# A change to a kernel

A Trainium2 kernel in Tile for eight cores. Each change is traced through the code before it is run; then its result is given, and at the end why.

## The reference

~~~python
import functools
import jax, jax.numpy as jnp
from jax import lax
import numpy as np
D_MODEL = 1024
BATCH = 1
SEQ = 256
DEPTH = 2
N_MIXERS = 2
N_SUB = 3
EPS = 1e-6
HG_KDIM = 128
HG_HEADS = D_MODEL // HG_KDIM
HG_VDIM = D_MODEL // HG_HEADS
HG_F = HG_HEADS * HG_KDIM
HG_CHUNK = 64
GM_FFN = 6 * D_MODEL
GM_HALF = GM_FFN // 2
GM_GROUPS = 8
GM_GDIM = GM_HALF // GM_GROUPS
GM_CHUNK = 128
D_FF = ((8 * D_MODEL // 3 + 127) // 128) * 128
N_HGRN = (DEPTH + 1) // 2
N_GMLP = DEPTH // 2
kernel_name = "hybrid_hgrn2_gmlp_macaron_adaln"
def rms_norm(h, g):
    hf = h.astype(jnp.float32)
    y = hf * lax.rsqrt(jnp.mean(hf * hf, axis=-1, keepdims=True) + EPS)
    return (y * g.astype(jnp.float32)).astype(h.dtype)
def layer_norm(h, g, b):
    hf = h.astype(jnp.float32)
    mu = jnp.mean(hf, axis=-1, keepdims=True)
    d = hf - mu
    y = d * lax.rsqrt(jnp.mean(d * d, axis=-1, keepdims=True) + EPS)
    return (y * g.astype(jnp.float32) + b.astype(jnp.float32)).astype(h.dtype)
def swiglu(h, w_in, w_out):
    a, b = jnp.split(h @ w_in, 2, axis=-1)
    return (jax.nn.silu(a) * b) @ w_out
def hgrn2_mix(h, w_in, w_out, out_norm, lb):
    B, S, _ = h.shape
    f32 = jnp.float32
    proj = h @ w_in
    q, f, i, g = jnp.split(proj, [HG_F, 2 * HG_F, 2 * HG_F + D_MODEL], axis=-1)
    q = jax.nn.silu(q.astype(f32))
    fx = f.astype(f32)
    log_f = jnp.logaddexp(jnp.log(lb), jnp.log1p(-lb) + jax.nn.log_sigmoid(fx))
    k = (1.0 - lb) * jax.nn.sigmoid(-fx)
    nc = S // HG_CHUNK
    def to_chunks(t, d):
        return t.reshape(B, nc, HG_CHUNK, HG_HEADS, d).transpose(1, 0, 3, 2, 4)
    qc = to_chunks(q, HG_KDIM)
    kc = to_chunks(k, HG_KDIM)
    vc = to_chunks(i.astype(f32), HG_VDIM)
    bc = jnp.cumsum(to_chunks(log_f, HG_KDIM), axis=3)
    causal = jnp.tril(jnp.ones((HG_CHUNK, HG_CHUNK), bool))[:, :, None]
    def step(state, inp):
        qb, kb, vb, bb = inp
        o_inter = jnp.einsum('bhtk,bhkv->bhtv', qb * jnp.exp(bb), state)
        diff = bb[:, :, :, None, :] - bb[:, :, None, :, :]
        decay = jnp.exp(jnp.where(causal, diff, -jnp.inf))
        scores = jnp.einsum('bhtk,bhtsk,bhsk->bhts', qb, decay, kb)
        o_intra = jnp.einsum('bhts,bhsv->bhtv', scores, vb)
        b_last = bb[:, :, -1:, :]
        k_dec = kb * jnp.exp(b_last - bb)
        new_state = state * jnp.exp(b_last[:, :, 0, :, None]) + jnp.einsum('bhsk,bhsv->bhkv', k_dec, vb)
        return new_state, o_inter + o_intra
    state0 = jnp.zeros((B, HG_HEADS, HG_KDIM, HG_VDIM), f32)
    _, o = lax.scan(step, state0, (qc, kc, vc, bc))
    o = o.transpose(1, 0, 3, 2, 4).reshape(B, S, HG_HEADS, HG_VDIM)
    gate = jax.nn.silu(g.astype(f32)).reshape(B, S, HG_HEADS, HG_VDIM)
    o = rms_norm(o, out_norm) * gate
    return o.reshape(B, S, D_MODEL).astype(h.dtype) @ w_out
def gmlp_mix(h, w_in, b_in, ln_g, ln_b, w_s, b_s, w_out):
    B, S, _ = h.shape
    z = jax.nn.gelu(h @ w_in + b_in)
    u, v = jnp.split(z, 2, axis=-1)
    v = layer_norm(v, ln_g, ln_b)
    nc = S // GM_CHUNK
    vc = v.reshape(B, nc, GM_CHUNK, GM_GROUPS, GM_GDIM)
    ws = w_s * jnp.tril(jnp.ones((GM_CHUNK, GM_CHUNK), w_s.dtype))[None]
    vm = jnp.einsum('gts,bnsgc->bntgc', ws, vc) + b_s.T[None, None, :, :, None]
    return (u * vm.reshape(B, S, GM_HALF)) @ w_out
def sublayer(x, fn, pre_g, post_g, shift, scale, gate, res_w):
    h = rms_norm(x, pre_g) * (1.0 + scale) + shift
    return x + res_w * gate * rms_norm(fn(h), post_g)
def setup_float32(seed: int = 0) -> dict:
    key = jax.random.key(0)
    ks = jax.random.split(key, 24)
    f32 = jnp.float32
    def nrm(k, shape, s):
        return s * jax.random.normal(k, shape, f32)
    return {
        "x": nrm(ks[0], (BATCH, SEQ, D_MODEL), 1.0),
        "c": nrm(ks[1], (BATCH, D_MODEL), 1.0),
        "ada_w": nrm(ks[2], (DEPTH, D_MODEL, 3 * N_SUB * D_MODEL), 0.5 * D_MODEL ** -0.5),
        "ada_b": nrm(ks[3], (DEPTH, 3 * N_SUB * D_MODEL), 0.02),
        "norm_pre": 1.0 + nrm(ks[4], (DEPTH, N_SUB, D_MODEL), 0.02),
        "norm_post": 1.0 + nrm(ks[5], (DEPTH, N_SUB, D_MODEL), 0.02),
        "ffn_w_in": nrm(ks[6], (DEPTH, 2, D_MODEL, 2 * D_FF), D_MODEL ** -0.5),
        "ffn_w_out": nrm(ks[7], (DEPTH, 2, D_FF, D_MODEL), D_FF ** -0.5),
        "hg_w_in": nrm(ks[8], (N_HGRN, D_MODEL, 2 * HG_F + 2 * D_MODEL), D_MODEL ** -0.5),
        "hg_w_out": nrm(ks[9], (N_HGRN, D_MODEL, D_MODEL), D_MODEL ** -0.5),
        "hg_out_norm": 1.0 + nrm(ks[10], (N_HGRN, HG_VDIM), 0.02),
        "hg_lb": nrm(ks[11], (DEPTH + 1, HG_F), 0.1),
        "gm_w_in": nrm(ks[12], (N_GMLP, D_MODEL, GM_FFN), D_MODEL ** -0.5),
        "gm_b_in": nrm(ks[13], (N_GMLP, GM_FFN), 0.02),
        "gm_ln_g": 1.0 + nrm(ks[14], (N_GMLP, GM_HALF), 0.02),
        "gm_ln_b": nrm(ks[15], (N_GMLP, GM_HALF), 0.02),
        "gm_w_s": nrm(ks[16], (N_GMLP, GM_GROUPS, GM_CHUNK, GM_CHUNK), GM_CHUNK ** -0.5),
        "gm_b_s": 1.0 + nrm(ks[17], (N_GMLP, GM_GROUPS, GM_CHUNK), 0.02),
        "gm_w_out": nrm(ks[18], (N_GMLP, GM_HALF, D_MODEL), GM_HALF ** -0.5),
    }
def reference_float32(x, c, ada_w, ada_b, norm_pre, norm_post, ffn_w_in, ffn_w_out,
              hg_w_in, hg_w_out, hg_out_norm, hg_lb,
              gm_w_in, gm_b_in, gm_ln_g, gm_ln_b, gm_w_s, gm_b_s, gm_w_out):
    B = x.shape[0]
    lb_all = jnp.cumsum(jax.nn.softmax(hg_lb.astype(jnp.float32), axis=0), axis=0)
    cond = jax.nn.silu(c)
    for i in range(DEPTH):
        mod = (cond @ ada_w[i] + ada_b[i]).reshape(B, 3 * N_SUB, D_MODEL)[:, :, None, :]
        j = i // N_MIXERS
        if i % N_MIXERS == 0:
            mixer = functools.partial(hgrn2_mix, w_in=hg_w_in[j], w_out=hg_w_out[j],
                                      out_norm=hg_out_norm[j], lb=lb_all[i])
        else:
            mixer = functools.partial(gmlp_mix, w_in=gm_w_in[j], b_in=gm_b_in[j], ln_g=gm_ln_g[j],
                                      ln_b=gm_ln_b[j], w_s=gm_w_s[j], b_s=gm_b_s[j], w_out=gm_w_out[j])
        fns = (functools.partial(swiglu, w_in=ffn_w_in[i, 0], w_out=ffn_w_out[i, 0]),
               mixer,
               functools.partial(swiglu, w_in=ffn_w_in[i, 1], w_out=ffn_w_out[i, 1]))
        res_ws = (0.5, 1.0, 0.5)
        for s in range(N_SUB):
            x = sublayer(x, fns[s], norm_pre[i, s], norm_post[i, s],
                         mod[:, 3 * s], mod[:, 3 * s + 1], mod[:, 3 * s + 2], res_ws[s])
    return x
_drawn_inputs = setup_float32
def setup_float32(seed=0):
    import zlib
    import numpy as np
    out = dict(_drawn_inputs(seed))
    spreads = {}
    factors = {'norm_pre': 4.254,
     'norm_post': 5.616,
     'hg_out_norm': 7.929,
     'hg_lb': 8.0,
     'gm_b_in': 8.0,
     'gm_ln_g': 8.0,
     'gm_ln_b': 8.0,
     'gm_b_s': 8.0}
    for name, (base, spread) in spreads.items():
        noise = np.random.default_rng([zlib.crc32(name.encode()), seed]).standard_normal(out[name].shape)
        drawn = base * np.exp(spread * noise) if base else spread * noise
        out[name] = __import__('jax').numpy.asarray(drawn.astype(out[name].dtype))
    for name, factor in factors.items():
        out[name] = (out[name] * factor).astype(out[name].dtype)
    return out
def setup_inputs():
    return {k: jnp.asarray(v).astype(jnp.bfloat16) for k, v in setup_float32(0).items()}
def reference(**inputs):
    out = reference_float32(**{k: v.astype(jnp.float32) for k, v in inputs.items()})
    return jax.tree.map(lambda v: v.astype(jnp.bfloat16), out)
~~~

## The kernel

This version passes the check below. Parts that the changes do not touch are left out, as marked.

~~~python
import ml_dtypes
import numpy as np
import concourse.bass as bass
from concourse import mybir
BF = mybir.dt.bfloat16
F32 = mybir.dt.float32
I32 = mybir.dt.int32
ACTF = mybir.ActivationFunctionType
OP = mybir.AluOpType
AX = mybir.AxisListType
ALL = ("core_a", "core_b", "hbm")
EPS = 1e-6
RSQRT_MAGIC = float(0x5F3759DF)
NCH = 8
FF = 352
KT = (128, 128, 96)
GC = 384
BIG = 2.0 ** 62
WINDOW = 3
FREE = 14
def input_shard_spec():
    return {
# ... lines 23 to 33 left out
def _tables():
# ... lines 35 to 37 left out
    G = np.zeros((n, 9, n), np.float32)
    M = np.zeros((n, 8, n), np.float32)
    for l in range(7):
        L = 2 << l
# ... lines 42 to 54 left out
def kernel(tc, ins, outs):
# ... lines 56 to 59 left out
    E = mybir.EngineType
    pe, act, dve, pool, sp = nc.tensor, nc.scalar, nc.vector, nc.gpsimd, nc.sync
# ... lines 62 to 67 left out
    ):
        a2a = [[xp.tile([128, 8, 128], BF, name=f"a2a{s}{h}") for h in range(2)] for s in range(6)]
        agb = [[xp.tile([128, 8, NCH, 16], BF, name=f"ag{s}{h}") for h in range(2)] for s in range(6)]
        modb = [xp.tile([128, 8, 24], F32, name=f"mod{i}") for i in range(6)]
        ag0 = [xp.tile([128, 8, NCH, 16], BF, name=f"agx{h}") for h in range(2)]
        lnst = [xp.tile([128, 8, 3], F32, name=f"lnst{h}") for h in range(2)]
# ... lines 74 to 78 left out
        ):
            sems = list(cc.sems)
            last = [None]
            def mm(*a, **k):
                last[0] = pe.matmul(*a, **k)
            def tr(*a, **k):
                last[0] = pe.transpose(*a, **k)
            def send(dst, src, **pat):
                sem = sems.pop()
                inc = cc.remote_dma_broadcast_einops(dst, src, remote_sem=sem, **pat)
                cc.wait_inc(sem, inc, acquire=[dst])
            flow = []
            queue = []
            def bulk(dst, src):
# ... lines 93 to 96 left out
                if len(flow) >= WINDOW and len(flow) > FREE:
                    tc.add_manual_dep(d.ins, flow[-WINDOW].ins.name, mybir.DependencyInfo(
                        mybir.DependencyClass.Sync, mybir.DependencyReason.DATA), reason="load window")
                if gate[0] is not None:
                    tc.add_manual_dep(d.ins, gate[0].ins.name, mybir.DependencyInfo(
# ... lines 102 to 106 left out
            def pump(n):
                for dst, src in queue[:n]:
                    d = sp.dma_start(out=dst, in_=src)
                    tc.add_manual_dep(d.ins, last[0].ins.name, mybir.DependencyInfo(
                        mybir.DependencyClass.Sync, mybir.DependencyReason.DATA), reason="load pace")
                del queue[:n]
            ada = {}
            def load_ada(i, eng=None):
                ada[i] = wp.tile([128, 3072], BF, name=f"ada{i}", tag="ada", bufs=3)
                src = ins["ada_w"][i // 3, :, (i % 3) * 3072:(i % 3 + 1) * 3072]
                if eng is not None:
                    eng.dma_start(out=ada[i][:], in_=src)
                else:
                    for k in range(4):
                        bulk(ada[i][:, k * 768:(k + 1) * 768], src[:, k * 768:(k + 1) * 768])
            load_ada(0, act)
            c_sb = cp.tile([128, 1], BF, name="c_sb")
            sp.dma_start(out=c_sb[:], in_=ins["c"][0].rearrange("(p o) -> p o", o=1))
            tab = cp.tile([128, 384 + 17 * 128], BF, name="tab")
            sp.dma_start(out=tab[:, 0:384], in_=tab_d[:, 0:384])
            xo = cp.tile([128, 2, 128], BF, name="xo")
            for h in range(2):
                sp.dma_start(out=xo[:, h, :], in_=x[0, bass.ds(pid * 16 + h * 128, 16), :].rearrange("t (c d) -> (t c) d", d=128))
            prm = cp.tile([96, 128], BF, name="prm")
            sp.dma_start(out=prm[0:48, :], in_=ins["norm_pre"].rearrange("l s (c d) -> (l s c) d", d=128))
            sp.dma_start(out=prm[48:96, :], in_=ins["norm_post"].rearrange("l s (c d) -> (l s c) d", d=128))
            adab = [cp.tile([72, 128], BF, name=f"adab{l}") for l in range(2)]
            sp.dma_start(out=adab[0][:], in_=ins["ada_b"][0].rearrange("(c d) -> c d", d=128))
            lbn = cp.tile([128, 3, 128], BF, name="lbn")
# ... lines 136 to 138 left out
            def load_ffn(i):
                l, j = i // 2, i % 2
                wi = wp.tile([128, NCH, 2, FF], BF, name=f"wi{i}", tag="wi", bufs=2)
# ... lines 142 to 151 left out
            def load_out(i):
                l, j = i // 2, i % 2
                wo = wp.tile([128, 3, 1024], BF, name=f"wo{i}", tag="wo", bufs=2)
                for k in range(3):
                    for q in range(2):
                        bulk(wo[0:KT[k], k, q * 512:(q + 1) * 512], ins["ffn_w_out"][l, j, k * 128:k * 128 + KT[k], q * 512:(q + 1) * 512])
                w_out[i] = wo
# ... lines 159 to 163 left out
            onesV = cp.tile([128, 128], BF, name="onesV")
            dve.memset(onesV[:], 1.0 / 128)
            ones1 = cp.tile([128, 128], BF, name="ones1")
            dve.memset(ones1[:], 1.0)
            epsc = cp.tile([128, 1], F32, name="epsc")
            dve.memset(epsc[:], EPS)
            nhalf = cp.tile([128, 1], F32, name="nhalf")
            dve.memset(nhalf[:], -0.5)
            def act_tables(name):
                act.preload_act_table_set(name)
            SILU, LN_EXP, GELU = "silu_and_others", "natural_log_exp_and_others", "gelu_apprx_tanh_and_others"
            identf = cp.tile([128, 128], F32, name="identf")
            statf = cp.tile([128, 128], F32, name="statf")
            act_tables(LN_EXP)
            ce = cp.tile([128, 1], F32, name="ce")
# ... lines 179 to 181 left out
            cond = cp.tile([128, 1], BF, name="cond")
# ... lines 183 to 185 left out
            def warm(dst, n):
                for _ in range(n):
                    mm(dst, ident, ident, start=True, stop=True)
            def idle(q, n):
                warm(pp.tile([128, 128], F32, name="ps_w", tag=f"y{q}")[:], n)
            def ada_mm(i):
                ps = pp.tile([128, 24], F32, name="ps_ada", tag="st")
                for j in range(24):
                    mm(ps[:, j:j + 1], ada[i][:, j * 128:(j + 1) * 128], cond[:], start=True, stop=True)
                sb = wk.tile([128, 24], F32, name="ada_sb")
                act.copy(sb[:], ps[:])
                send(modb[i][:], sb[:], repeat="R p f -> S p R f")
            def rows_to_cols(src, rows, name, tag="st"):
                ps = pp.tile([128, rows], BF, name="ps_rt", tag=tag)
                tr(ps[:], src, tab[0:rows, 0:rows])
                sb = cp.tile([128, rows], F32, name=name)
                dve.tensor_copy(sb[:], ps[:])
                return sb
            coefs = {}
            def mods_dve(i):
                eng = dve if i == 0 else pool
                red = wk.tile([128, 24], F32, name="mods_r")
                dve.tensor_reduce(red[:], modb[i][:].rearrange("p r j -> p j r"), AX.X, OP.add)
                m = cp.tile([128, 24], F32, name=f"mods{i}")
                eng.tensor_tensor(m[:], red[:], adabT[i // 3][:, (i % 3) * 24:(i % 3 + 1) * 24], OP.add)
                ac = wk.tile([128, 2, NCH], F32, name="ac")
                eng.tensor_scalar(m[:, 8:16], m[:, 8:16], 1.0, None, OP.add)
                eng.tensor_tensor(ac[:, 0, :], m[:, 8:16], prmT[:, i * 8:i * 8 + 8], OP.mult)
                eng.tensor_tensor(ac[:, 1, :], m[:, 16:24], prmT[:, 48 + i * 8:56 + i * 8], OP.mult)
                coefs[i] = [ac, m[:, 0:8]]
            def mods_bc(i):
                ac = coefs[i][0]
                acb = wk.tile([128, 2, 16, NCH], F32, name="acb", tag="acb", bufs=1)
                src = ac[:].unsqueeze(2).broadcast_to([128, 2, 16, NCH])
                if i == 1:
                    act.copy(acb[:], src)
                else:
                    pool.tensor_copy(acb[:], src)
                coefs[i].append(acb)
            def mods_pe(i):
                acb = coefs[i][2]
                ps = pp.tile([128, 2, 128], F32, name="ps_ac", tag="st")
                for j in range(2):
                    mm(ps[:, j, :], acb[:, j].rearrange("p t c -> p (t c)"), identf[:], start=True, stop=True)
                tb = wk.tile([128, 2, 128], F32, name="act")
                act.copy(tb[:], ps[:])
                coefs[i] = (tb[:, 0, :], coefs[i][1], tb[:, 1, :])
            def bc_ch(ap):
                return ap.unsqueeze(2).broadcast_to([128, NCH, 16])
            def row_sq(src, ss):
                jk = wk.tile([128, 128], BF, name="c_sq")
                act.activation(jk[:], src, ACTF.Square, accum_out=ss)
            def tok_mean(ss, n, name):
                ps = pp.tile([128, n], F32, name="ps_st", tag="st")
                mm(ps[:], statf[:], ss, start=True, stop=True)
                return ps
            def rsqrt(v, name):
                y = wk.tile([128, 1], F32, name=name)
                pool.tensor_tensor(y[:], v, nhalf[:], OP.pow)
                return y
            h_now = {}
            def publish(s, h, hb):
                buf = agb[s][h] if s >= 0 else ag0[h]
                send(buf[:], hb, repeat="R p c t -> S p R c t")
                h_now[h] = lambda ch: buf[:, :, ch, :]
            def contig(s, h, hc):
                dve.tensor_copy(hc[:].rearrange("p c (r t) -> p r c t", t=16), agb[s][h][:])
            adabT = [None, None]
            xres = [cp.tile([128, 128], F32, name=f"xres{h}") for h in range(2)]
            ss0 = [wk.tile([128, 1], F32, name="c_s0") for h in range(2)]
# ... lines 256 to 258 left out
            vsq = [[cp.tile([128, 1], F32, name=f"vsq{h}{q}") for q in range(2)] for h in range(2)]
            r0 = []
            for h in range(2):
                ps = pp.tile([128, 1], F32, name="ps_r0", tag=f"o{h}")
# ... lines 263 to 271 left out
            for h in range(2):
                xr.append(wk.tile([128, 128], BF, name="c_hs"))
                act.activation(xr[h][:], xo[:, h, :], ACTF.Copy, scale=r0[h][:])
                pt0.append(pp.tile([128, 128], F32, name="ps_pt", tag=f"y{h}"))
# ... lines 276 to 278 left out
            for h in range(2):
                pt = pt0[h][:].rearrange("p (t c) -> p c t", t=16)
                ha = wk.tile([128, NCH, 16], F32, name="c_xa")
                dve.tensor_tensor(ha[:], pt, bc_ch(coefs[0][0][:, 0, :]), OP.mult)
                hb = wk.tile([128, NCH, 16], BF, name="c_hb")
# ... lines 284 to 287 left out
            onm = cp.tile([128, 1], BF, name="onm")
            sp.dma_start(out=onm[:], in_=ins["hg_out_norm"][0].rearrange("(p o) -> p o", o=1))
            load_ada(1)
            hwi = wp.tile([128, NCH, 4, 128], BF, name="hwi")
# ... lines 292 to 297 left out
            hwo = wp.tile([128, 1024], BF, name="hwo")
            bulk(hwo[:], ins["hg_w_out"][0])
            gbu = cp.tile([3, 128], BF, name="gbu")
            sp.dma_start(out=gbu[:], in_=ins["gm_b_in"][0, bass.ds(pid * GC, GC)].rearrange("(a b) -> a b", b=128))
            gbv = cp.tile([1, GC], BF, name="gbv")
            sp.dma_start(out=gbv[:], in_=ins["gm_b_in"][:, bass.ds(pid * GC + 8 * GC, GC)])
            glg = cp.tile([128, GC], BF, name="glg")
            sp.dma_start(out=glg[:], in_=ins["gm_ln_g"].broadcast_to([128, GC]))
            glb = cp.tile([1, GC], BF, name="glb")
            sp.dma_start(out=glb[:], in_=ins["gm_ln_b"][:, :])
            gws = cp.tile([128, 128], BF, name="gws")
            sp.dma_start(out=gws[:], in_=ins["gm_w_s"][0, 0])
            gbs = cp.tile([1, 128], BF, name="gbs")
# ... lines 311 to 317 left out
            gwi = wp.tile([128, NCH, 2, GC], BF, name="gwi")
# ... lines 319 to 321 left out
            gwo = wp.tile([128, 3, 1024], BF, name="gwo")
# ... lines 323 to 327 left out
            lb_max = cp.tile([128, 128], F32, name="lb_mx")
            dve.tensor_tensor(lb_max[:], lbn[:, 0, :], lbn[:, 1, :], OP.max)
            dve.tensor_tensor(lb_max[:], lb_max[:], lbn[:, 2, :], OP.max)
            lb_e = cp.tile([128, 3, 128], F32, name="lb_e")
# ... lines 332 to 339 left out
            def emit_out(s, h, lhs, rhs, parts):
                po = [pp.tile([128, 4, 128], F32, name="ps_o", tag=f"o{b}") for b in range(2)]
                src = wk.tile([128, 8, 16, NCH], BF, name="a2a_src")
                n = len(parts)
                def unit(kt):
                    for b in range(2):
                        for d in range(4):
                            mm(po[b][:, d, :], lhs(kt, b * 4 + d), rhs(kt), start=(kt == 0 and d == 0), stop=(kt == n - 1 and d == 3), skip_group_check=True)
                        if kt < n - 1:
                            continue
                        o_v = po[b][:].rearrange("p c (s t) -> p s t c", t=16)
                        s_v = src[:, :, :, b * 4:b * 4 + 4]
                        if b == 0:
                            dve.tensor_copy(s_v, o_v)
                        else:
                            evac[0] = act.copy(s_v, o_v)
                    if kt == n - 1:
                        send(a2a[s][h][:], src[:].rearrange("p s t c -> p s (t c)"), rearrange="R p S f -> S p R f")
                return [lambda kt=kt: unit(kt) for kt in range(n)]
            def ffn_units(i, s, h):
                hv = h_now[h]
                hid = [wk.tile([128, 128], BF, name=f"hid{j}") for j in range(3)]
                pab = [None] * 3
                def w_unit(j, ab):
                    n = KT[j]
                    if ab == 0:
                        pab[j] = pp.tile([128, 2, 128], F32, name="ps_ab", tag=f"ab{j}")
                    p = pab[j]
                    if j == 0 and ab == 0:
                        warm(p[:, 0, :], 26 if s == 0 and h == 0 else 4)
                    for k in range(NCH):
                        mm(p[0:n, ab, :], w_in[i][:, k, ab, j * 128:j * 128 + n], hv(k), start=(k == 0), stop=(k == NCH - 1))
                def post(j):
                    n, p = KT[j], pab[j]
                    e = wk.tile([128, 128], F32, name="f_e")
                    act.activation(e[0:n, :], p[0:n, 0, :], ACTF.Silu)
                    dve.tensor_tensor(hid[j][0:n, :], e[0:n, :], p[0:n, 1, :], OP.mult)
                o = emit_out(s, h, lambda kt, ch: w_out[i][0:KT[kt], kt, ch * 128:(ch + 1) * 128],
                             lambda kt: hid[kt][0:KT[kt], :], KT)
                u = {f"{'ab'[ab]}{j}": (lambda j=j, ab=ab: w_unit(j, ab)) for j in range(3) for ab in range(2)}
                u.update({f"p{j}": (lambda j=j: post(j)) for j in range(3)})
                u.update({f"w{j}": o[j] for j in range(3)})
                return u
            def hg_setup_b():
                e = hg_keep["e"]
                sm = cp.tile([128, 128], F32, name="lb_s")
# ... lines 386 to 388 left out
                lb = cp.tile([128, 128], F32, name="lb_n")
                dve.tensor_tensor(lb[:], e[:, 0, :], sm[:], OP.mult)
                oml = cp.tile([128, 128], F32, name="oml_n")
                dve.tensor_scalar(oml[:], lb[:], -1.0, 1.0, OP.mult, OP.add)
                lbh = cp.tile([128, 128], BF, name="lb_h")
                dve.tensor_copy(lbh[:], oml[:])
                lbl = cp.tile([128, 128], BF, name="lb_l")
                dve.tensor_tensor(lbl[:], oml[:], lbh[:], OP.subtract)
                hg_keep["hl"] = (lb, lbh, lbl)
            def hg_setup_c():
                lb, lbh, lbl = hg_keep["hl"]
                ps = pp.tile([128, 128], F32, name="ps_lb", tag="st")
                mm(ps[:, 0:1], lbh[:], ident[:, 0:1], start=True, stop=False)
                mm(ps[:, 0:1], lbl[:], ident[:, 0:1], start=False, stop=True)
                omt = cp.tile([128, 1], F32, name="omt")
                dve.tensor_copy(omt[:], ps[:, 0:1])
                onf = cp.tile([128, 1], F32, name="onf")
                dve.tensor_copy(onf[:], onm[:])
                hg_keep["c"] = (lb, omt, onf)
                adabT[1] = rows_to_cols(adab[1][:], 72, "adabT1", "y1")
            def hg_units(s, h):
# ... lines 410 to 412 left out
                def u_hc():
                    t["hc"] = wk.tile([128, NCH, 128], BF, name="h_contig")
                    contig(s - 1, h, t["hc"])
                def u_nat():
                    pfi = pp.tile([128, 2, 128], F32, name="ps_fi", tag="ab0")
                    for k in range(NCH):
                        mm(pfi[:], t["hc"][:, k, :], hwi[:, k, 1:3, :], start=(k == 0), stop=(k == NCH - 1))
                    e = wk.tile([128, 128], F32, name="hg_e", tag="b6")
                    act.activation(e[:], pfi[:, 0, :], ACTF.Exp, scale=-1.0)
                    dve.tensor_scalar(e[:], e[:], BIG, None, OP.min)
                    r = wk.tile([128, 128], F32, name="hg_r", tag="b7")
                    dve.tensor_tensor(r[:], e[:], lb[:], OP.mult)
                    ln1 = wk.tile([128, 128], F32, name="hg_ln1", tag="f_e")
# ... lines 426 to 428 left out
                def u_nat2():
                    r, ln1, pfi = t["r"], t["ln1"], t["pfi"]
                    ln = wk.tile([128, 128], F32, name="hg_ln")
                    dve.tensor_tensor(ln[:], r[:], ln1[:], OP.subtract)
                    hi = wk.tile([128, 128], BF, name="hg_hi")
                    dve.tensor_copy(hi[:], ln[:])
                    lo = wk.tile([128, 128], BF, name="hg_lo")
                    dve.tensor_tensor(lo[:], ln[:], hi[:], OP.subtract)
                    t.update(hi=hi, lo=lo)
                def u_v():
                    v = cp.tile([128, 128], BF, name=f"hg_v{h}")
                    act.copy(v[:], t["pfi"][:, 1, :])
                    t["v"] = v
                def u_tr(j):
                    if j == 0:
                        t["pq"] = pp.tile([128, 3, 128], F32, name="ps_qfg", tag="ab1")
                        t["e3"] = wk.tile([128, 3, 128], F32, name="hg_e3", tag="b3")
                        warm(t["pq"][:, 0, :], 8 if h == 0 else 0)
                    pq = t["pq"]
                    col = (0, 1, 3)[j]
                    for k in range(NCH):
                        mm(pq[:, j, :], hwi[:, k, col, :], hv(k), start=(k == 0), stop=(k == NCH - 1))
                def u_ex():
                    pq, e = t["pq"], t["e3"]
                    act.activation(e[:, 0:3:2, :], pq[:, 0:3:2, :], ACTF.Exp, scale=-1.0)
                    act.activation(e[:, 1, :], pq[:, 1, :], ACTF.Exp)
                def u_r3(a, b):
                    e = t["e3"][:, a:b, :]
                    dve.tensor_scalar(e, e, BIG, None, OP.min)
                    if a == 0:
                        t["r3"] = wk.tile([128, 3, 128], F32, name="hg_r3", tag="b5")
                    r = t["r3"][:, a:b, :]
                    act.activation(r, e, ACTF.Ln, bias=1.0)
                    act.activation(r, r, ACTF.Exp, scale=-1.0)
                def u_arg():
                    pa = [pp.tile([128, 4, 128], F32, name="ps_arg", tag=f"o{b}") for b in range(2)]
                    for b in range(2):
                        for q, w in enumerate((t["hi"], t["lo"])):
                            if b == 0:
                                mm(pa[0][:], w[:], Gt[:, 0:512], start=(q == 0), stop=(q == 1))
                            else:
                                mm(pa[1][:, 0:3, :], w[:], Gt[:, 512:896], start=(q == 0), stop=False, skip_group_check=True)
                                mm(pa[1][:, 3, :], w[:], Gt[:, (7 + h) * 128:(8 + h) * 128], start=False, stop=(q == 1), skip_group_check=True)
                    t["pa"] = pa
                def u_E(b):
                    if b == 0:
                        t["E"] = wk.tile([128, 8, 128], BF, name="hg_E", tag="b0")
                    act.activation(t["E"][:, b * 4:b * 4 + 4, :], t["pa"][b][:], ACTF.Exp)
                def u_qkg():
                    r, pq = t["r3"], t["pq"]
                    kq = wk.tile([128, 2, 128], BF, name="hg_kq")
                    dve.tensor_scalar(kq[:, 0, :], r[:, 1, :], omt[:, 0:1], None, OP.mult)
                    dve.tensor_tensor(kq[:, 1, :], r[:, 0, :], pq[:, 0, :], OP.mult)
                    t.update(kq=kq, kT=kq[:, 0, :], qT=kq[:, 1, :])
                def u_g():
                    r, pq = t["r3"], t["pq"]
                    gT = wk.tile([128, 128], F32, name="hg_gT")
                    dve.scalar_tensor_tensor(gT[:], pq[:, 2, :], onf[:], r[:, 2, :], OP.mult, OP.mult)
                    t["gT"] = gT
                def u_x(b):
                    Ex = t["E"]
                    if b == 0:
                        t["x"] = wk.tile([128, 2, 8, 128], BF, name="hg_x", tag="b1")
                        t["kx"], t["qx"] = t["x"][:, 0], t["x"][:, 1]
                        if h == 0:
                            hg_keep["kx"], hg_keep["v"] = t["kx"], t["v"]
                    sl = slice(b * 4, b * 4 + 4)
                    dve.tensor_tensor(t["x"][:, :, sl, :], Ex[:, sl, :].unsqueeze(1).broadcast_to([128, 2, 4, 128]),
                                      t["kq"][:].unsqueeze(2).broadcast_to([128, 2, 4, 128]), OP.mult)
                def u_sc(b):
                    if b == 0:
                        t["P"] = wk.tile([128, 8, 128], BF, name="hg_P", tag="b2")
                    P, kx, qx = t["P"], t["kx"], t["qx"]
                    psc = pp.tile([128, 4, 128], F32, name="ps_sc", tag=f"o{b}")
                    for j in range(4):
                        l = b * 4 + j
                        if l < 7:
                            mm(psc[:, j, :], kx[:, l, :], qx[:, l, :], start=True, stop=True)
                        else:
                            mm(psc[:, j, :], t["kT"], t["qT"], start=True, stop=True)
                    dve.tensor_tensor(P[:, b * 4:b * 4 + 4, :], psc[:], Mt[:, b * 4:b * 4 + 4, :], OP.mult)
                    if b == 1 and h == 1:
                        pcx = pp.tile([128, 128], F32, name="ps_cx", tag="ab2")
                        mm(pcx[:], hg_keep["kx"][:, 7, :], qx[:, 7, :], start=True, stop=True)
                        Px = wk.tile([128, 128], BF, name="hg_Px")
                        act.copy(Px[:], pcx[:])
                        t["Px"] = Px
                def u_ho():
                    P = t["P"]
                    po = pp.tile([128, 128], F32, name="ps_ho", tag="ab2")
                    if h == 1:
                        mm(po[:], hg_keep["v"][:], t["Px"][:], start=True, stop=False)
                    for l in range(8):
                        mm(po[:], t["v"][:], P[:, l, :], start=(l == 0 and h == 0), stop=(l == 7))
                    osq = wk.tile([128, 128], BF, name="hg_osq")
                    act.activation(osq[:], po[:], ACTF.Square)
                    og = wk.tile([128, 128], F32, name="hg_og", tag="b7")
                    dve.tensor_tensor(og[:], t["gT"][:], po[:], OP.mult)
                    t.update(osq=osq, og=og)
                def u_hn():
                    osq, og = t["osq"], t["og"]
                    pst = pp.tile([128, 128], F32, name="ps_hst", tag="ab2")
                    mm(pst[:], onesV[:], osq[:], start=True, stop=True)
                    lr = wk.tile([128, 128], F32, name="hg_lr", tag="b6")
                    act.activation(lr[:], pst[:], ACTF.Ln, bias=epsc[:])
                    act.activation(lr[:], lr[:], ACTF.Exp, scale=-0.5)
                    oh = wk.tile([128, 128], BF, name="hg_oh")
                    dve.tensor_tensor(oh[:], og[:], lr[:], OP.mult)
                    t["oh"] = oh
                u = dict(hc=u_hc, nat=u_nat, nat2=u_nat2, v=u_v, ex=u_ex, r3=lambda: u_r3(0, 3), E0=lambda: u_E(0), E1=lambda: u_E(1), x0=lambda: u_x(0), x1=lambda: u_x(1), gt=u_g, q=lambda: u_tr(0), g=lambda: u_tr(2), f=lambda: u_tr(1), arg=u_arg, qkg=u_qkg,
                         sc0=lambda: u_sc(0), sc1=lambda: u_sc(1), ho=u_ho, hn=u_hn)
                (u["out"],) = emit_out(
                    s, h, lambda kt, ch: hwo[:, ch * 128:(ch + 1) * 128], lambda kt: t["oh"][:], (128,))
                return u
            gm = {}
            def gm_setup(i):
                if i == 0:
                    gm["bu"] = rows_to_cols(gbu[:], 3, "gm_bu", "y0")
                    ps = pp.tile([128, 128], BF, name="ps_wsT", tag="st")
                    tr(ps[:], gws[:], ident)
                    wsT = cp.tile([128, 128], BF, name="wsT")
                    dve.tensor_tensor(wsT[:], tri, ps[:], OP.mult)
                    gm["wsT"] = wsT
                    return
                ps2 = pp.tile([1, 128], F32, name="ps_wsum", tag="y1")
                mm(ps2[:], ones1[:, 0:1], gm["wsT"][:], start=True, stop=True)
                wsr = cp.tile([1, 128], F32, name="wsr")
                dve.tensor_copy(wsr[:], ps2[:])
                wsh = cp.tile([1, 128], BF, name="wsh")
                dve.tensor_copy(wsh[:], wsr[:])
                wsl = cp.tile([1, 128], BF, name="wsl")
                dve.tensor_tensor(wsl[:], wsr[:], wsh[:], OP.subtract)
                gm["rows"] = (wsh, wsl)
            def gm_units(s, h):
                t = {}
                hv = h_now[h]
                def u_hc():
                    t["hc"] = wk.tile([128, NCH, 128], BF, name="h_contig")
                    contig(s - 1, h, t["hc"])
                def u_v():
                    pv = pp.tile([128, GC], F32, name="ps_v", tag="ab0")
                    for k in range(NCH):
                        mm(pv[:], t["hc"][:, k, :], gwi[:, k, 1, :], start=(k == 0), stop=False)
                    mm(pv[:], ones1[0:1, :], gbv[:], start=False, stop=True)
                    t["pv"] = pv
                def u_vg():
                    pv = t["pv"]
                    vg = wk.tile([128, GC], BF, name="gm_vg", tag="b0")
                    act.activation(vg[:], pv[:], ACTF.Gelu_apprx_tanh)
                    st = wk.tile([128, 6], F32, name="gm_bn")
                    dve.bn_stats(st[:], vg[:])
                    mv = wk.tile([128, 2], F32, name="gm_mv")
                    dve.bn_aggr(mv[:], st[:])
                    tp = wk.tile([128, 3], F32, name="gm_tp")
# ... lines 583 to 587 left out
                def u_u(j):
                    if j == 0:
                        t["pu"] = pp.tile([128, 3, 128], F32, name="ps_u", tag="ab1")
                        t["uT"] = wk.tile([128, 3, 128], BF, name="gm_uT", tag="b3")
                        if h == 0:
                            warm(t["pu"][:, 0, :], 8)
                    pu, uT = t["pu"], t["uT"]
                    for k in range(NCH):
                        mm(pu[:, j, :], gwi[:, k, 0, j * 128:(j + 1) * 128], hv(k), start=(k == 0), stop=(k == NCH - 1))
                def u_ug():
                    for j in range(3):
                        act.activation(t["uT"][:, j, :], t["pu"][:, j, :], ACTF.Gelu_apprx_tanh, bias=gm["bu"][:, j:j + 1])
                def u_b():
                    wsh, wsl = gm["rows"]
                    t["psp"] = pp.tile([128, 3, 128], F32, name="ps_sp", tag="ab2")
                    for j in range(3):
                        gl = glb[:, j * 128:(j + 1) * 128]
                        mm(t["psp"][:, j, :], gl, wsh[:], start=(j == 0), stop=False, skip_group_check=True)
                        mm(t["psp"][:, j, :], gl, wsl[:], start=False, stop=False, skip_group_check=True)
                        mm(t["psp"][:, j, :], ones1[0:1, :], gbs[:], start=False, stop=False, skip_group_check=True)
                def u_ln():
                    mv = wk.tile([128, 2], F32, name="gm_mv2")
                    dve.bn_aggr(mv[:], lnst[h][:].rearrange("p r f -> p (r f)"))
                    dve.tensor_scalar(mv[:, 1:2], mv[:, 1:2], EPS, None, OP.add)
                    rs = rsqrt(mv[:, 1:2], "gmr")[:]
                    t.update(mv=mv, rs=rs)
                def u_vh():
                    mv = t["mv"]
                    vh = wk.tile([128, GC], BF, name="gm_vh", tag="b5")
                    dve.scalar_tensor_tensor(vh[:], t["vg"][:], mv[:, 0:1], glg[:], OP.subtract, OP.mult)
                    t["vh"] = vh
                def u_wr():
                    wr = wk.tile([128, 128], BF, name="gm_wr")
                    dve.tensor_scalar(wr[:], gm["wsT"][:], t["rs"], None, OP.mult)
                    t["wr"] = wr
                def u_sp():
                    hid = wk.tile([128, 3, 128], BF, name="gm_hid", tag="b6")
                    for j in range(3):
                        mm(t["psp"][:, j, :], t["vh"][:, j * 128:(j + 1) * 128], t["wr"][:], start=False, stop=True, skip_group_check=True)
                    for j in range(3):
                        dve.tensor_tensor(hid[:, j, :], t["uT"][:, j, :], t["psp"][:, j, :], OP.mult)
                    t["hid"] = hid
                u = dict(hc=u_hc, v=u_v, vg=u_vg, ug=u_ug, u0=lambda: u_u(0), u1=lambda: u_u(1), u2=lambda: u_u(2), b=u_b, ln=u_ln, vh=u_vh, wr=u_wr, sp=u_sp)
                o = emit_out(s, h, lambda kt, ch: gwo[:, kt, ch * 128:(ch + 1) * 128], lambda kt: t["hid"][:, kt, :], (128,) * 3)
                u.update(o0=o[0], o1=o[1], o2=o[2])
                return u
            xb = [cp.tile([128, 128], BF, name=f"xb{h}") for h in range(2)]
            def chain_segs(s, h):
                t = {}
                C = coefs[s][2]
                v_old, v_new = vsq[h][s % 2], vsq[h][(s + 1) % 2]
                def c_y():
                    py = pp.tile([128, 128], F32, name="ps_y", tag=f"y{h}")
                    for r in range(8):
                        mm(py[:], a2a[s][h][:, r, :], ident, start=(r == 0), stop=(r == 7))
                    ss = wk.tile([128, 3], F32, name="c_ss")
                    row_sq(py[:], ss[:, 0:1])
                    t.update(ss=ss, py=py)
                def c_d():
                    ss, py = t["ss"], t["py"]
                    yc = wk.tile([128, 128], F32, name="c_yc")
                    dve.tensor_tensor(yc[:], C, py[:], OP.mult)
                    if s < 5:
                        jk = wk.tile([128, 128], F32, name="c_jk")
                        dve.tensor_tensor_reduce(jk[:], xres[h][:], yc[:], 2.0, 0.0, OP.mult, OP.add, ss[:, 1:2])
                        if (s, h) in ((0, 1), (1, 0)):
                            j2 = wk.tile([128, 128], F32, name="c_jk")
# ... lines 655 to 658 left out
                def c_s():
                    ss = t["ss"]
                    ps = tok_mean(ss[:, 0:1], 1, "rp")
                    v = wk.tile([128, 1], F32, name="rpv")
                    dve.tensor_scalar(v[:], ps[:], EPS, None, OP.add)
                    t["r"] = rsqrt(v[:], "rp")
                    if s < 5:
                        q = wk.tile([128, 1], F32, name="c_q")
                        dve.reciprocal(q[:], v[:])
                        t["q"] = q
                def c_m():
                    r = t["r"][:]
                    if s == 5:
                        xb = wk.tile([128, 128], BF, name="c_xb")
                        dve.scalar_tensor_tensor(xb[:], t["yc"][:], r, xres[h][:], OP.mult, OP.add)
                        send(agb[s][h][:].rearrange("p r c t -> p r (c t)"), xb[:], repeat="R p f -> S p R f")
                        return
                    ps = tok_mean(t["ss"][:, 1:3], 2, "rq")
                    w = wk.tile([128, 1], F32, name="c_w")
                    dve.scalar_tensor_tensor(w[:], ps[:, 1:2], t["q"][:], v_old[:], OP.mult, OP.add)
                    dve.scalar_tensor_tensor(v_new[:], ps[:, 0:1], r, w[:], OP.mult, OP.add)
                    t["rq"] = rsqrt(v_new[:], "rq")
                def c_x():
                    dve.scalar_tensor_tensor(xres[h][:], t["yc"][:], t["r"][:], xres[h][:], OP.mult, OP.add)
                    xa = wk.tile([128, 128], F32, name="c_xa")
                    dve.tensor_tensor(xa[:], xres[h][:], coefs[s + 1][0], OP.mult)
                    t["xa"] = xa
                def c_h():
                    hs = wk.tile([128, 128], BF, name="c_hs")
                    dve.tensor_scalar(hs[:], t["xa"][:], t["rq"][:], None, OP.mult)
                    t["hs"] = hs
                def c_t():
                    pt = pp.tile([128, 128], F32, name="ps_pt", tag=f"y{h}")
                    mm(pt[:], t["hs"][:], ident, start=True, stop=True)
                    hb = wk.tile([128, NCH, 16], BF, name="c_hb")
                    dve.tensor_tensor(hb[:], pt[:].rearrange("p (t c) -> p c t", t=16), bc_ch(coefs[s + 1][1]), OP.add)
                    publish(s, h, hb[:])
                return dict(Y=c_y, D=c_d, S=c_s, M=c_m, W=c_x, H=c_h, T=c_t)
            def final(h):
                src = agb[5][h][:].rearrange("p r c t -> p r (c t)")
                dst = out[0, h * 128:(h + 1) * 128, :].rearrange("(r t) (c d) -> (t c) r d", t=16, d=128)
                d = sp.dma_start(out=dst, in_=src)
                if h == 0:
                    tc.add_manual_dep(d.ins, evac[0].ins.name, mybir.DependencyInfo(
                        mybir.DependencyClass.Sync, mybir.DependencyReason.DATA), reason="queue order")
            def run(order, *dicts, **fns):
                table = {}
                for d in dicts:
                    table.update(d)
                table.update(fns)
                for n in order.split():
                    if n.isdigit():
                        pump(int(n))
                    elif n[0] == "K":
                        idle(int(n[1]), int(n[2:]))
                    elif n in table:
                        table[n]()
            def pre(p, d):
                return {p + k: v for k, v in d.items()}
            def mods_fns(i):
                return dict(AD=lambda: ada_mm(i), MD=lambda: mods_dve(i), MB=lambda: mods_bc(i), MP=lambda: mods_pe(i))
            def ffn(i, s, c, orders, **fns):
                for h in range(2):
                    run(orders[h], ffn_units(i, s, h), c, fns)
                    c = chain_segs(s, h)
                return c
            PLAIN = ("a0 4 b0 p0 Y 3 a1 D S b1 M W H a2 b2 p1 p2 w0 T MD MB {0} w1 w2",
                     "MP a0 4 b0 p0 Y 3 a1 D S b1 M W H a2 b2 p1 p2 w0 T {1} w1 w2 AD")
            def plain(g0="", g1=""):
                return [o.format(g0, g1) for o in PLAIN]
            c = ffn(0, 0, {}, ("a0 a1 a2 LB b0 p0 b1 p1 b2 p2 LC MP0 w0 w1 w2 AD",
                               "a0 b0 p0 Y a1 D S MD MB b1 M MP W H a2 b2 p1 p2 w0 T w1 w2"),
                    MP0=lambda: mods_pe(0), LB=hg_setup_b, LC=hg_setup_c, **mods_fns(1))
            act_tables(LN_EXP)
            u = hg_units(1, 0)
            run("q hc nat 5 g f Y ex 5 nat2 r3 arg S D M K036 qkg E0 E1 v x0 W H x1 T sc0 sc1 K008 gt", u, c, mods_fns(2))
            w = hg_units(1, 1)
            run("5 2hc 1ho 2q 1hn 2nat 1out 2g 2f 2ex 2nat2 AD 2arg K112 4 2r3 2E0 2E1 2qkg 2x0", pre("1", u), pre("2", w), mods_fns(2))
            c = chain_segs(1, 0)
            run("Y 5 2v 2x1 D S MD MB 2sc0 M MP 2sc1 W H K124 T 2gt 2ho 2hn K012 2out 4", pre("2", w), c, mods_fns(2))
            act_tables(SILU)
            c = chain_segs(1, 1)
            def both(i):
                f, g = mods_fns(i + 1), mods_fns(i + 2)
                return dict(f, AD=g["AD"])
            o = plain("G0", "G1")
            c = ffn(1, 2, c, (o[0].replace("a0 4 b0", "a0 7 b0 A3"), o[1]), G0=lambda: gm_setup(0), G1=lambda: gm_setup(1), A3=mods_fns(3)["AD"], **both(2))
            c = ffn(2, 3, c, plain(), **both(3))
            act_tables(GELU)
            u = gm_units(4, 0)
            run("u0 4 hc v vg Y u1 S D 4 u2 ug ln M W b K016 vh H wr T MD MB", u, c, mods_fns(5))
            w = gm_units(4, 1)
            run("1sp 1o0 1o1 1o2 2u0 2hc MP 2v 4 2vg 2u1", pre("1", u), pre("2", w), mods_fns(5))
            c = chain_segs(4, 0)
            run("Y D S 2u2 2ug 2ln M 2b K126 2vh 2wr W H T 2sp 2o0 2o1 2o2", pre("2", w), c, mods_fns(5))
            act_tables(SILU)
            c = chain_segs(4, 1)
            pump(99)
            c = ffn(3, 5, c, ("a0 b0 p0 Y a1 D S b1 M W H a2 b2 p1 p2 w0 T w1 w2", "a0 b0 p0 Y a1 D S b1 p1 M a2 b2 p2 w0 w1 w2"))
            final(0)
            run("Y D S M", c)
            final(1)
~~~

## The check

Each version is built for the chip and then run in the instruction-level simulator with its race detector on. The run must end, and the outputs must be finite and agree with the reference within bounds. A version can fail by a data race, a semaphore race, a deadlock, NaN or inf, wrong values, a read of memory that it has not written, or a refusal by the build. The simulator fills memory that was never written with NaN and refuses most reads of bytes that still belong to an earlier tile. Tile gives a tile its slot at its first write; tiles of one tag take their slots in the order in which the code first writes them, while other ready work may be reordered; a deadlock over slots is found when the kernel is built.

## Change 1, to the kernel above

~~~diff
--- before.py
+++ after.py
@@ -498,7 +498,7 @@
                 def u_sc(b):
                     if b == 0:
                         t["P"] = wk.tile([128, 8, 128], BF, name="hg_P", tag="b2")
-                    P, kx, qx = t["P"], t["kx"], t["qx"]
+                    kx, qx = t["kx"], t["qx"]
                     psc = pp.tile([128, 4, 128], F32, name="ps_sc", tag=f"o{b}")
                     for j in range(4):
                         l = b * 4 + j
@@ -506,13 +506,15 @@
                             mm(psc[:, j, :], kx[:, l, :], qx[:, l, :], start=True, stop=True)
                         else:
                             mm(psc[:, j, :], t["kT"], t["qT"], start=True, stop=True)
-                    dve.tensor_tensor(P[:, b * 4:b * 4 + 4, :], psc[:], Mt[:, b * 4:b * 4 + 4, :], OP.mult)
+                    t[f"psc{b}"] = psc
                     if b == 1 and h == 1:
                         pcx = pp.tile([128, 128], F32, name="ps_cx", tag="ab2")
                         mm(pcx[:], hg_keep["kx"][:, 7, :], qx[:, 7, :], start=True, stop=True)
                         Px = wk.tile([128, 128], BF, name="hg_Px")
                         act.copy(Px[:], pcx[:])
                         t["Px"] = Px
+                def u_P(b):
+                    dve.tensor_tensor(t["P"][:, b * 4:b * 4 + 4, :], t[f"psc{b}"][:], Mt[:, b * 4:b * 4 + 4, :], OP.mult)
                 def u_ho():
                     P = t["P"]
                     po = pp.tile([128, 128], F32, name="ps_ho", tag="ab2")
@@ -536,7 +538,7 @@
                     dve.tensor_tensor(oh[:], og[:], lr[:], OP.mult)
                     t["oh"] = oh
                 u = dict(hc=u_hc, nat=u_nat, nat2=u_nat2, v=u_v, ex=u_ex, r3=lambda: u_r3(0, 3), E0=lambda: u_E(0), E1=lambda: u_E(1), x0=lambda: u_x(0), x1=lambda: u_x(1), gt=u_g, q=lambda: u_tr(0), g=lambda: u_tr(2), f=lambda: u_tr(1), arg=u_arg, qkg=u_qkg,
-                         sc0=lambda: u_sc(0), sc1=lambda: u_sc(1), ho=u_ho, hn=u_hn)
+                         P0=lambda: u_P(0), P1=lambda: u_P(1), sc0=lambda: u_sc(0), sc1=lambda: u_sc(1), ho=u_ho, hn=u_hn)
                 (u["out"],) = emit_out(
                     s, h, lambda kt, ch: hwo[:, ch * 128:(ch + 1) * 128], lambda kt: t["oh"][:], (128,))
                 return u
@@ -624,10 +626,12 @@
                     hid = wk.tile([128, 3, 128], BF, name="gm_hid", tag="b6")
                     for j in range(3):
                         mm(t["psp"][:, j, :], t["vh"][:, j * 128:(j + 1) * 128], t["wr"][:], start=False, stop=True, skip_group_check=True)
+                    t["hid"] = hid
+                def u_sh():
+                    hid = t["hid"]
                     for j in range(3):
                         dve.tensor_tensor(hid[:, j, :], t["uT"][:, j, :], t["psp"][:, j, :], OP.mult)
-                    t["hid"] = hid
-                u = dict(hc=u_hc, v=u_v, vg=u_vg, ug=u_ug, u0=lambda: u_u(0), u1=lambda: u_u(1), u2=lambda: u_u(2), b=u_b, ln=u_ln, vh=u_vh, wr=u_wr, sp=u_sp)
+                u = dict(hc=u_hc, v=u_v, vg=u_vg, ug=u_ug, u0=lambda: u_u(0), u1=lambda: u_u(1), u2=lambda: u_u(2), b=u_b, ln=u_ln, vh=u_vh, wr=u_wr, sp=u_sp, sh=u_sh)
                 o = emit_out(s, h, lambda kt, ch: gwo[:, kt, ch * 128:(ch + 1) * 128], lambda kt: t["hid"][:, kt, :], (128,) * 3)
                 u.update(o0=o[0], o1=o[1], o2=o[2])
                 return u
@@ -731,26 +735,31 @@
                     MP0=lambda: mods_pe(0), LB=hg_setup_b, LC=hg_setup_c, **mods_fns(1))
             act_tables(LN_EXP)
             u = hg_units(1, 0)
-            run("q hc nat 5 g f Y ex 5 nat2 r3 arg S D M K036 qkg E0 E1 v x0 W H x1 T sc0 sc1 K008 gt", u, c, mods_fns(2))
+            run("q hc nat 5 g f Y ex 5 nat2 r3 S arg D M E0 qkg E1 v x0 W x1 sc0 H T P0 sc1 P1 gt", u, c, mods_fns(2))
             w = hg_units(1, 1)
-            run("5 2hc 1ho 2q 1hn 2nat 1out 2g 2f 2ex 2nat2 AD 2arg K112 4 2r3 2E0 2E1 2qkg 2x0", pre("1", u), pre("2", w), mods_fns(2))
+            run("5 2hc 1ho 2q 1hn 2nat 1out 2g 2f 2ex 2nat2 AD 2arg 4 2r3", pre("1", u), pre("2", w), mods_fns(2))
             c = chain_segs(1, 0)
-            run("Y 5 2v 2x1 D S MD MB 2sc0 M MP 2sc1 W H K124 T 2gt 2ho 2hn K012 2out 4", pre("2", w), c, mods_fns(2))
+            f0 = ffn_units(1, 2, 0)
+            run("Y MD 2E0 2qkg 2E1 D S 2x0 MB M 5 2v 2x1 MP 2sc0 W H T 2P0 2sc1 2P1 2gt 2ho 2hn Fa0 Fb0 2out 4", pre("2", w), pre("F", f0), c, mods_fns(2))
             act_tables(SILU)
             c = chain_segs(1, 1)
             def both(i):
                 f, g = mods_fns(i + 1), mods_fns(i + 2)
                 return dict(f, AD=g["AD"])
             o = plain("G0", "G1")
-            c = ffn(1, 2, c, (o[0].replace("a0 4 b0", "a0 7 b0 A3"), o[1]), G0=lambda: gm_setup(0), G1=lambda: gm_setup(1), A3=mods_fns(3)["AD"], **both(2))
+            f = dict(G0=lambda: gm_setup(0), G1=lambda: gm_setup(1), A3=mods_fns(3)["AD"], **both(2))
+            run(o[0].replace("a0 4 b0", "7 A3"), f0, c, f)
+            c = chain_segs(2, 0)
+            run(o[1], ffn_units(1, 2, 1), c, f)
+            c = chain_segs(2, 1)
             c = ffn(2, 3, c, plain(), **both(3))
             act_tables(GELU)
             u = gm_units(4, 0)
-            run("u0 4 hc v vg Y u1 S D 4 u2 ug ln M W b K016 vh H wr T MD MB", u, c, mods_fns(5))
+            run("u0 4 hc v vg Y u1 S D 4 u2 ug ln vh M b wr W H sp T sh MD MB", u, c, mods_fns(5))
             w = gm_units(4, 1)
-            run("1sp 1o0 1o1 1o2 2u0 2hc MP 2v 4 2vg 2u1", pre("1", u), pre("2", w), mods_fns(5))
+            run("1o0 1o1 1o2 2u0 2hc MP 2v 4 2vg 2u1", pre("1", u), pre("2", w), mods_fns(5))
             c = chain_segs(4, 0)
-            run("Y D S 2u2 2ug 2ln M 2b K126 2vh 2wr W H T 2sp 2o0 2o1 2o2", pre("2", w), c, mods_fns(5))
+            run("Y D S 2u2 2ug 2ln 2vh M 2b 2wr W H 2sp T 2sh 2o0 2o1 2o2", pre("2", w), c, mods_fns(5))
             act_tables(SILU)
             c = chain_segs(4, 1)
             pump(99)
~~~

### Trace

1. The diff, hunk by hunk.
 - `u_sc`: the masked product leaves. The scores tile stays in `t["psc0"]` / `t["psc1"]` (PSUM tags o0, o1), and `t["P"]` (tag b2) is still named at b == 0.
 - `u_P(b)`: new; DVE multiplies psc by Mt into `P[:, b*4:b*4+4, :]`. Its table entries are `P0`, `P1`.
 - `u_sp`: keeps the three matmuls into `t["psp"]` (ab2). The new `u_sh` does the three DVE products into hid (b6).
 - Schedules: hgrn runs reordered, with idle `K…` units dropped. `f0 = ffn_units(1, 2, 0)` is built before the third hgrn run, and `Fa0 Fb0` run in it. The call `ffn(1, 2, …)` is opened into two runs. The gmlp runs are reordered, with `sp` and `sh` around T.

2. `u_sc` / `u_P`, h = 0. Order: `arg … E0 qkg E1 v x0 W x1 sc0 H T P0 sc1 P1 gt`.
 - arg writes pa[0] (o0) and pa[1] (o1); E0 and E1 read them on ScalarE before sc0 and sc1 write the next tiles of those tags.
 - psc is `[128, 4, 128]` F32, 2048 bytes, one bank. Does P0 read a bank that something later has taken? The next o0 writer after sc0 is `1out`, after P0, so P0 is among the accessors that its slot's release depends on.
 - P slices 0:4 and 4:8 are both written by P0 and P1 before `1ho` reads `P[:, l, :]` for l = 0…7. P's first write moves to P0, which changes no order within tag b2.
 - Operands: one PSUM input, one SBUF input, SBUF output on DVE. The Trainium skill's PSUM page allows VectorE at most one PSUM tensor input, which this keeps. This closes.

3. Same for h = 1: `2sc0 W H T 2P0 2sc1 2P1 2gt 2ho 2hn Fa0 Fb0 2out`.
 - 2E0 and 2E1 read pa before 2sc0 and 2sc1.
 - pcx uses ab2, read into Px by ScalarE before ho's po takes ab2.
 - `hg_keep["kx"]` from h = 0 lives until 2sc1, while 2x0 writes a second b1 tile; the earlier schedule also wrote 2x0 before 2sc1, so the number of live b1 tiles is equal. No new slot demand appears.

4. Chain order in the first hgrn run: S now precedes D.
 - `c_s` needs `t["ss"][:, 0:1]`, written in Y by `row_sq`, and does not need yc. D writes `ss[:, 1:2]` and the rest of its lines are partly left out. M needs `ss[:, 1:3]`, `t["q"]` and `t["r"]`; D and S both precede it.
 - W needs yc (D) and r (S). H needs xa (W) and rq (M). T needs hs (H). All hold. Tag y1: py's last printed reader is D, before T's pt.

5. Third hgrn run: `Y MD … D S … MB M … MP 2sc0 W`.
 - MD makes `coefs[2]`, MB appends acb, MP replaces it by the triple, then W reads `coefs[s + 1][0]` with s = 1, that is `coefs[2][0]`. AD(2) ran in the run before. Tag st serves S, M and MP in turn, each with its reader emitted before the next. Closes.

6. Names in `run`: does "2P0" or "Fa0" get read as a pump count or an idle? `n.isdigit()` is false for both, and neither begins with K. `pre("F", f0)` gives `Fa0` and `Fb0`. The names resolve.

7. `f0`: what does it bind when it is built? `ffn_units` begins with `hv = h_now[h]`, evaluated at the call. `h_now[h]` is replaced by `publish(s, h, hb)`, which stores `lambda ch: buf[:, :, ch, :]` over `agb[s][h]`.
 - Sequence for h = 0: `c_t` of `chain_segs(0, 0)` publishes agb[0][0], the hgrn input for the first 128 tokens.
 - Then `c = chain_segs(1, 0)`, then `f0 = ffn_units(1, 2, 0)`. No T of chain (1, 0) has run, since it is inside the following `run`. So hv is the closure over agb[0][0].
 - In that run, T calls `publish(1, 0, …)`, which sends agb[1][0] and rebinds `h_now[0]`. The local hv of f0 is not changed by a dictionary rebind.
 - Before the change the call stood inside `ffn`, after that run, so hv was agb[1][0].

8. Is hv looked up again later? `w_unit` uses `hv(k)` in `mm(p[0:n, ab, :], w_in[i][:, k, ab, …], hv(k), …)`, a closure variable. For Fa0, k = 0, 3 and 7 all read `agb[0][0][:, :, k, :]`. The later a1, b1, a2 and b2, run from the same f0 table, read it too. No line rebinds hv.
 - Are these bytes written? Yes: they arrived by the send of s = 0, and each agb tile has its own name. So the read is of finite, ordered data, but of the wrong sublayer.

9. Size of the effect. Sublayer 2 for tokens 0–127 computes swiglu of the normalized, modulated input of sublayer 1. `a2a[2][0]` then carries it, and `chain_segs(2, 0)` adds its normalized output to xres[0] with gate and `norm_post` (scaled by 5.616). Layers 3 to 5 continue from it. The hidden vector differs in modulation coefficients and lacks the hgrn residual, so the error is a sizeable part of that branch, not rounding.

10. Weights for the earlier Fa0: pumps now before it are 5+5+5+4+5; the `4` after 2out and the `7` now follow Fa0 and Fb0. Whether parts of wi1 wait in `queue` then depends on `bulk`, `load_ffn` and left-out load lines, so this stays undecided.

11. The opened ffn: `o[0].replace("a0 4 b0", "7 A3")` leaves p0 first, with pab[0] (ab0) filled by Fa0 and Fb0; pfi's last reader 2v precedes Fa0. f0's po and hid were named early, but slots come at first write, after 2out uses o0 and o1. `ffn_units(1, 2, 1)` is built after T of (1, 1), so its hv is agb[1][1]; only f0 is stale.

12. gmlp: vh needs mv (ln) and vg; wr needs rs; sp follows b, vh and wr; sh reads uT (ug) and psp, one PSUM input. In the next run `1o0` reads hid after sh. psp's next ab2 writer is 2b, after sh. Closes.

13. Weighing. Nothing traced adds an unordered access or a wait cycle. The stale hv of step 7 is met on every schedule and gives finite, differing outputs. The undecided point of step 10 could bring an unwritten read, but no printed line shows it. The forecast is wrong values.

Verdict before the run: it gives wrong values (chance of passing: 4 in 100).

### Result

The version gave wrong values.

~~~text
AssertionError: relative error 3.326481e-01 > 2e-2
assert 0.33264805144344706 < 0.02
~~~

## Trying a fix

Step 7 found it: `f0 = ffn_units(1, 2, 0)` fixes `hv` before T of `chain_segs(1, 0)` publishes `agb[1][0]`. The message's relative error 3.326481e-01 against 2e-2 fits the stale input. Repair must look up `h_now[h]` at use; moving the call would lose Fa0 and Fb0.

~~~diff
--- before.py
+++ after.py
@@ -358,5 +358,5 @@
                 return [lambda kt=kt: unit(kt) for kt in range(n)]
             def ffn_units(i, s, h):
-                hv = h_now[h]
+                hv = lambda ch: h_now[h](ch)
                 hid = [wk.tile([128, 128], BF, name=f"hid{j}") for j in range(3)]
                 pab = [None] * 3
~~~

Fa0 and Fb0 follow T, so every lookup of f0 yields agb[1][0]. The other ffn runs publish only the opposite half while their units are emitted, so their inputs stay the same. No tile is added. The new dependency of Fa0 on the arriving send points backwards only. A race in the new reads of `agb[1][0]` is the main remaining risk; missing weights are unlikely, since the failed run came out finite. Chance of passing: 90 in 100.

The patched version passed the check.

The pass confirms that the stale input was the whole value error in the simulator; the patched version was not run on a chip. It cures the fault and adds only the order that reading `agb[1][0]` needs, so it keeps `Fa0` and `Fb0` early. The cause's "Repair must look up `h_now[h]` at use; moving the call would lose Fa0 and Fb0" is false: the order string could be split between `T` and `Fa0`, with `f0` built there.

## Why change 1 failed

The deciding rule comes from the code: a local name keeps the closure it was given, whatever the dictionary holds later. Before the change, `ffn_units` was called inside `ffn`, after the hgrn run had ended, and that position alone kept the binding fresh. A chip would be harmed too, since the emitted program itself names the wrong buffer.

The trace in hindsight. The forecast was right. Step 7 decided it, by setting the call of `ffn_units` against the `T` that rebinds `h_now[0]`, and step 8 confirmed that no later line looks it up again.

Two small false steps. Step 4 says that S "now" precedes D; the old order string already had `arg S D M`, and what moved is `S` ahead of `arg`. Step 11 says the opened string "leaves p0 first"; after the replacement it begins `7 A3 p0`, so `A3`, an `ada_mm`, is emitted before it. Nothing depends on either.

Step 10 could not be closed without the left-out `bulk` and `load_ffn` lines. Its doubt is settled for the simulator: the patched version has the same pumps and the same place for `Fa0` and `Fb0`, and it passed. It was a doubt, not a second fault.

To carry over. When a change builds a table of closures earlier so that some units can be emitted sooner, check each value captured at the call against the later line that rebinds it, such as `h_now[h]` in `publish`.
